# A change to a kernel

A Trainium2 kernel in Tile. Each change is traced through the code before it is run; then its result is given, and at the end why.

## The inputs

From the reference program:

~~~python
D_MODEL = 2048
BATCH = 1
SEQ = 256
DEPTH = 1
D_MIX = D_MODEL
D_MLSTM = D_MIX // 2
D_HGRN = D_MIX - D_MLSTM
M_HEADS = 4
M_DV = D_MLSTM // M_HEADS
M_DQK = M_DV // 2
H_HEADS = 8
H_DH = D_HGRN // H_HEADS
CONV_W = 4
CHUNK = 64
D_FF = int(math.ceil(8 * D_MODEL / 3 / 256)) * 256
N_MOD = 6
EPS = 1e-5
DEEPNORM_ALPHA = (2 * DEPTH) ** 0.25
DEEPNORM_BETA = (8 * DEPTH) ** -0.25
IN_COLS = (2 * M_HEADS * M_DQK,
           D_MLSTM,
           D_MLSTM,
           M_HEADS,
           M_HEADS,
           D_HGRN,
           D_HGRN,
           D_HGRN,
           D_HGRN)
D_IN = sum(IN_COLS)
SPLIT_IDX = tuple(int(s) for s in np.cumsum(IN_COLS)[:-1])
kernel_name = "hymba_mlstm_hgrn2_deepnorm_adaln"
_first_inputs = setup_inputs
_narrow_inputs = setup_inputs
~~~

The reference program's inputs, by name, type and shape:

~~~text
x: float32 [1, 256, 2048]
c: float32 [1, 2048]
w_mod: float32 [1, 2048, 12288]
b_mod: float32 [1, 12288]
w_in: float32 [1, 2048, 7176]
conv_w: float32 [1, 4, 1024]
conv_b: float32 [1, 1024]
b_igate: float32 [1, 4]
b_fgate: float32 [1, 4]
mlstm_norm_w: float32 [1, 1024]
hgrn_norm_w: float32 [1, 1024]
lb_logits: float32 [1, 1024]
w_out: float32 [1, 2048, 2048]
ln1_g: float32 [1, 2048]
ln1_b: float32 [1, 2048]
w_gate: float32 [1, 2048, 5632]
w_up: float32 [1, 2048, 5632]
w_down: float32 [1, 5632, 2048]
ln2_g: float32 [1, 2048]
ln2_b: float32 [1, 2048]
~~~

## The kernel

This version passes the check below. Parts that the changes do not touch are left out, as marked.

~~~python
import concourse.bass as bass
from concourse import mybir
F32 = mybir.dt.float32
F32R = mybir.dt.float32r
U8 = mybir.dt.uint8
AF = mybir.ActivationFunctionType
ALU = mybir.AluOpType
P = 128
T = 256
D = 2048
KT = D // P
DFF = 5632
FB = DFF // P
ALPHA = 2.0 ** 0.25
# ... lines 15 to 31 stand in the diff
        for c in range(2):
            plan.append((k, 1, SECT["fq"] + 1024 * c, 1024))
    def four(k0, s, c0):
        if s in "iv":
# ... lines 36 to 41 left out
    for s in ("v", "o"):
        for i in range(2):
            for g in range(NG):
                four(g * KG, s, SECT[s] + 512 * i)
    return plan
def build(nc, tc, d):
# ... lines 48 to 58 stand in the diff
        def A(dt=F32, n=2048, name="a"):
            cnt[0] += 1
            return big.tile([P, n], dt, tag="a", name=f"{name}{cnt[0]}")
        def M(n=1024, name="m"):
            cnt[0] += 1
            return med.tile([P, n], F32, tag="m", name=f"{name}{cnt[0]}")
        def ps():
            cnt[0] += 1
            return psp.tile([P, 512], F32, tag="ps", name=f"ps{cnt[0]}")
        def S(n, tag, p=P, bufs=None, dt=F32):
# ... lines 69 to 121 stand in the diff
            tt(lo, src, hi.bitcast(F32), ALU.subtract)
        def pair(n):
            return [A(F32R, name=f"{n}h{i}") for i in range(2)], [A(F32R, name=f"{n}l{i}") for i in range(2)]
        def kt(tiles, k):
            t = tiles[k // 8]
            return t[:, (k % 8) * T : (k % 8) * T + T]
# ... lines 128 to 137 left out
        def gA(banks, h, l, nk, n, uh, ul, k0, first, last):
            for t in range(2):
                o = banks[t][:, :n]
                for k in range(nk):
                    w = slice(k * n, k * n + n)
                    a = kt(uh, k0 + k)[:, t * P : t * P + P]
                    b = kt(ul, k0 + k)[:, t * P : t * P + P]
                    mm(o, a, h[:, w], start=first and k == 0, stop=False, skip_group_check=True)
# ... lines 146 to 154 stand in the diff
            if s == "fq":
                o = acc["q" if i < 4 else "f"][:, (i % 4) * 512 : (i % 4) * 512 + 512]
            elif s == "i":
                o = acc["i"][:, i[1] * 1024 + i[0] * 512 : i[1] * 1024 + i[0] * 512 + 512]
# ... lines 159 to 162 left out
            else:
                tt(o, b, o, ALU.add)
        wi = [0]
        def next_win():
            i = wi[0]
# ... lines 168 to 185 stand in the diff
            evac(0, "fq", i, fqb[i])
        def four(s, banks, k0, first, last):
            for c, (h, l) in enumerate(next_win()):
                if s in "iv":
                    gA(banks, h, l, 2, 512, uh, ul, k0 + 2 * c, first and c == 0, last and c == 1)
                else:
                    gB(banks[c : c + 1], h, l, 4, 256, uh, ul, k0, first, last)
                yield c
        def group_tile(g, s, i):
            banks = [ps(), ps()]
# ... lines 196 to 201 stand in the diff
        def full_k(s, i, out):
            banks = [ps(), ps()]
            for g in range(NG):
                for _ in four(s, banks, g * KG, g == 0, g == NG - 1):
                    yield
            for j, b in enumerate(banks):
# ... lines 208 to 224 stand in the diff
        lb, lnm = lbt[:, 16:24], lbt[:, 24:32]
        yy = {}
        def lower_bound():
            e, pr = lbt[:, 0:8], lbt[:, 8:16]
            tt(e, pc("lb", 0, 8), pc("lb", 0, 8), ALU.subtract)
            act(e, e, AF.Exp)
            nc.vector.reciprocal(pr, e)
            tt(pr, pr, e, ALU.mult)
            tt(lb, pr, pr, ALU.subtract)
            act(lnm, lb, AF.Ln, scale=-1.0, bias=1.0)
        def hgrn(hf):
            W = 1024
            hs = slice(hf * W, hf * W + W)
            q, f, gg, iv = acc["q"][:, hs], acc["f"][:, hs], acc["g"][:, hs], acc["i"]
# ... lines 239 to 242 left out
            ls = M(name="ls")
# ... lines 244 to 247 left out
            for h in range(4):
                sl = slice(h * T, h * T + T)
                act(t2[:, sl], t2[:, sl], AF.Ln, scale=lb[:, 4 * hf + h : 4 * hf + h + 1], bias=1.0)
            yield
            lf = M(name="lf")
            tt(lf, ls, t2, ALU.add)
# ... lines 254 to 269 stand in the diff
            cm = S(T, "cm", bufs=1)
            def blocks(l, r):
                o = ps()
                for i in range(8):
# ... lines 274 to 286 left out
            for li, c in enumerate(LEVELS):
# ... lines 288 to 292 left out
                tt(v(w, 0), v(kb, 0), ref, ALU.add)
                tt(v(w, 1), v(b, 1), ref, ALU.subtract)
                act(w, w, AF.Exp)
                tt(v(w, 1), v(w, 1), v(q, 1), ALU.mult)
# ... lines 297 to 319 stand in the diff
            c4 = lambda t: t.rearrange("p (h c t) -> p h c t", h=4, c=4)
            for c in range(3):
                tt(c4(ke)[:, :, c, :], c4(kb)[:, :, c, :], c4(b)[:, :, c, 63:64].broadcast_to([P, 4, 64]), ALU.add)
            act(c4(ke)[:, :, 0:3, :], c4(ke)[:, :, 0:3, :], AF.Exp)
            act(c4(qe)[:, :, 1:4, :], c4(b)[:, :, 1:4, :], AF.Exp)
            e3 = S(8, "eb").rearrange("p (h c) -> p h c", h=4)
            nc.vector.tensor_copy(e3, c4(qe)[:, :, 1:3, 63])
            tt(c4(qe)[:, :, 1:4, :], c4(qe)[:, :, 1:4, :], c4(q)[:, :, 1:4, :], ALU.mult)
            yield
            o = ps()
# ... lines 330 to 345 stand in the diff
                o = ps()
# ... lines 347 to 359 stand in the diff
                for j in range(2):
                    h = 2 * hp + j
                    stt(rs[:, j * T : j * T + T], rs[:, j * T : j * T + T], pc("hn", 4 * hf + h), gg[:, h * T : h * T + T], ALU.mult, ALU.mult)
# ... lines 363 to 397 stand in the diff
            stt(row(1), row(1), 0.0, row(2), ALU.min, ALU.subtract)
            nc.gpsimd.memset(row(3), 1.0)
            nc.vector.tensor_tensor_scan(row(4), row(3), row(1), 0.0, ALU.mult, ALU.add)
            tt(row(0), row(0), row(4), ALU.subtract)
            nc.vector.tensor_tensor_scan(row(5), row(3), row(0), 0.0, ALU.mult, ALU.max)
            tt(row(4), row(4), row(5), ALU.add)
            ts(row(6), row(5), -1.0, None, ALU.mult)
            act(row(7), row(4), AF.Exp, scale=-1.0)
            o = ps()
            for t in range(2):
# ... lines 408 to 552 stand in the diff
                act(rs, rs, AF.Exp, scale=-0.5)
                return mu, rs
        n1 = Norm(z, xa, lambda k: col(2, k), None)
# ... lines 556 to 590 stand in the diff
        n2 = None
        wd = 0
        for half in range(2):
# ... lines 594 to 600 stand in the diff
            j0 = 0
            if half == 0:
# ... lines 603 to 608 stand in the diff
                            wsl = slice(j * P, j * P + P)
# ... lines 610 to 617 stand in the diff
                bank = ps()
                for w in range(2):
                    o = bank[:, w * T : w * T + T]
                    for c, (h, l) in enumerate(wtile(d["wg2"][(half * HB + j - 8) * 2 + w])):
                        for k in range(8):
                            wsl = slice(k * P, k * P + P)
                            kk = 8 * c + k
                            mm(o, h[:, wsl], kt(u2h, kk), start=kk == 0 and w == 0, stop=False, skip_group_check=True)
# ... lines 626 to 655 stand in the diff
def lay(x, c, w_mod, b_mod, w_in, conv_w, conv_b, b_igate, b_fgate, mlstm_norm_w, hgrn_norm_w, lb_logits, w_out, ln1_g, ln1_b, w_gate, w_up, w_down, ln2_g, ln2_b):
    import numpy as np
    def tile(w, k0, nk, c0, n):
# ... lines 659 to 678 stand in the diff
    a["wd"] = np.stack([np.concatenate([tile(wd, 22 * half + k0, nk, j * P, 256)] + [np.zeros((P, 512), np.float32)] * (nk == 6), axis=1) for half in range(2) for j in range(0, KT, 2) for k0, nk in ((0, 8), (8, 8), (16, 6))])
    kc = np.zeros((P, NCST), np.float32)
    s = np.arange(P)
# ... lines 682 to 686 left out
    a["kc"] = kc
    mk = np.zeros((P, 160), np.float32)
    for i, cc in enumerate((1, 2, 4, 8, 16)):
# ... lines 690 to 695 stand in the diff
    import concourse.bacc as bacc
    import concourse.tile as tile
    from concourse.bass_utils import run_bass_kernel_spmd as run
# ... lines 699 to 707 left out
~~~

## The check

Each version is built for the chip and then run in the instruction-level simulator with its race detector on. The run must end, and the outputs must be finite and agree with the reference within bounds. A version can fail by a data race, a semaphore race, a deadlock, NaN or inf, wrong values, a read of memory that it has not written, or a refusal by the build. The simulator fills memory that was never written with NaN and refuses most reads of bytes that still belong to an earlier tile. Tile gives a tile its slot at its first write; tiles of one tag take their slots in the order in which the code first writes them, while other ready work may be reordered; a deadlock over slots is found when the kernel is built.

## Change 1, to the kernel above

~~~diff
--- before.py
+++ after.py
@@ -15,17 +15,21 @@
 EPS = 1e-5
 LEVELS = (2, 4, 8, 16, 32)
 SECT = {"fq": 3080, "qk": 0, "i": 5128, "g": 6152, "v": 1024, "o": 2048}
-GROUP_TILES = [("fq", 0), ("fq", 1), ("fq", 2), ("fq", 3), ("qk", 0), ("qk", 1), ("i", 0), ("i", 1), ("g", 0), ("g", 1)]
+GROUP_TILES = [("fq", 0), ("fq", 1), ("fq", 2), ("fq", 3), ("qk", 0), ("qk", 1), ("g", 0), ("g", 1), ("i", 0), ("i", 1)]
 NG = 4
 KG = KT // NG
 PK = {}
 _at = 0
-for _n, _w in (("bmod", 96), ("cw", 32), ("cb", 8), ("mn", 8), ("hn", 8), ("lb", 8), ("l1g", 16), ("l1b", 16), ("l2g", 16), ("l2b", 16), ("big", 1), ("bfg", 1)):
+for _n, _w in (("bmod", 96), ("cw", 32), ("cb", 8), ("mn", 8), ("hn", 8), ("lb", 8), ("l1g", 16), ("l1b", 16), ("l2g", 16), ("l2b", 16), ("big", 1), ("bfg", 1), ("c", 16)):
     PK[_n] = (_at, _at + _w)
     _at += _w
 NPK = _at
 CST = {"ident": (0, 128), "diag": (128, 160), "causal": (160, 544), "none": (544, 544)}
 NCST = 544
+PE_SECT = (2,)
+DVE_SECT = ()
+RATE = (1.2, 1.2, 1.2)
+CFG = dict(big=12, med=9, wr=5, mr=3, wh=3, wl=3, s5=3, t=4)
 def win_plan():
     plan = []
     for k in range(KG):
@@ -48,11 +52,12 @@
     from contextlib import ExitStack
     with ExitStack() as ctx:
         cst = ctx.enter_context(tc.tile_pool(name="cst", bufs=1))
-        wr = ctx.enter_context(tc.tile_pool(name="wr", bufs=3))
-        wh = ctx.enter_context(tc.tile_pool(name="wh", bufs=3))
-        wl = ctx.enter_context(tc.tile_pool(name="wl", bufs=3))
-        big = ctx.enter_context(tc.tile_pool(name="big", bufs=12))
-        med = ctx.enter_context(tc.tile_pool(name="med", bufs=9))
+        wr = ctx.enter_context(tc.tile_pool(name="wr", bufs=CFG["wr"]))
+        wh = ctx.enter_context(tc.tile_pool(name="wh", bufs=CFG["wh"]))
+        wl = ctx.enter_context(tc.tile_pool(name="wl", bufs=CFG["wl"]))
+        mr = ctx.enter_context(tc.tile_pool(name="mr", bufs=CFG["mr"]))
+        big = ctx.enter_context(tc.tile_pool(name="big", bufs=CFG["big"]))
+        med = ctx.enter_context(tc.tile_pool(name="med", bufs=CFG["med"]))
         sm = ctx.enter_context(tc.tile_pool(name="sm", bufs=2))
         psp = ctx.enter_context(tc.tile_pool(name="psp", bufs=8, space=bass.MemoryType.PSUM))
         cnt = [0]
@@ -69,53 +74,103 @@
             cnt[0] += 1
             kw = {} if bufs is None else {"bufs": bufs}
             return sm.tile([p, n], dt, tag=tag, name=f"{tag}{cnt[0]}", **kw)
+        sets = {AF.Exp: "natural_log_exp_and_others", AF.Ln: "natural_log_exp_and_others", AF.Silu: "silu_and_others", AF.Sigmoid: "sigmoid_and_others"}
+        table = {"set": None, "load": None, "used": []}
+        order = mybir.DependencyInfo(mybir.DependencyClass.NoSync, mybir.DependencyReason.DATA)
+        def use_set(f):
+            if table["set"] == sets[f]:
+                return
+            load = nc.scalar.preload_act_table_set(sets[f]).ins
+            for i in table["used"]:
+                tc.add_manual_dep(load, i.name, order, reason="table")
+            table.update(set=sets[f], load=load, used=[])
         def act(out, in_, f, **kw):
-            nc.scalar.activation(out, in_, f, **kw)
+            if f in sets:
+                use_set(f)
+            i = nc.scalar.activation(out, in_, f, **kw).ins
+            if f in sets:
+                tc.add_manual_dep(i, table["load"].name, order, reason="table")
+                table["used"].append(i)
         tt = nc.vector.tensor_tensor
         ts = nc.vector.tensor_scalar
         stt = nc.vector.scalar_tensor_tensor
         mm = nc.tensor.matmul
         cb = A(name="cb")
-        nc.sync.dma_start(cb, d["c"].broadcast_to([P, D]))
+        crow = M(name="crow")
+        nc.sync.dma_start(crow[0:1], d["c"][:, 0:1024])
+        nc.sync.dma_start(crow[64:65], d["c"][:, 1024:2048])
         pk = cst.tile([P, NPK], F32, name="pk")
         nc.sync.dma_start(pk, d["pk"])
         kc = cst.tile([P, NCST], F32, name="kc")
         mk = cst.tile([P, 160], U8, name="mk")
-        xT = [A(name="xT") for _ in range(2)]
         def pc(n, i=0, w=1):
             return pk[:, PK[n][0] + i : PK[n][0] + i + w]
         ident = kc[:, 0:128]
         eps = cst.tile([P, 1], F32, name="eps")
         nc.gpsimd.memset(eps, EPS)
         ones = {}
-        for n in (128, 256, 1024, 2048):
+        for n in (128, 256, 768, 2048):
             ones[n] = cst.tile([P, P], F32, name=f"ones{n}")
             nc.gpsimd.memset(ones[n], 1.0 / n)
         one = cst.tile([P, P], F32, name="one1")
         nc.gpsimd.memset(one, 1.0)
-        act(cb, cb, AF.Silu)
+        for i in range(4):
+            o = ps()
+            p0 = 64 * (i // 2)
+            mm(o, one[p0 : p0 + 1, :], crow[p0 : p0 + 1, 512 * (i % 2) : 512 * (i % 2) + 512], start=True, stop=True)
+            act(cb[:, 512 * i : 512 * i + 512], o, AF.Silu)
         init = cst.tile([P, 96], F32, name="init")
         nc.vector.tensor_copy(init, pc("bmod", 0, 96))
         for s in (1, 2, 4, 5):
-            ts(init[:, 16 * s : 16 * s + 16], pc("bmod", 16 * s, 16), 1.0, None, ALU.add) if s != 3 else None
+            ts(init[:, 16 * s : 16 * s + 16], pc("bmod", 16 * s, 16), 1.0, None, ALU.add)
+        ca = cst.tile([P, 16], F32, name="ca")
+        act(ca, pc("c", 0, 16), AF.Silu)
         modc = cst.tile([P, 96], F32, name="modc")
         def mod(j):
-            t = wr.tile([P, 2048], F32, tag="w", name=f"m{j}")
-            nc.sync.dma_start(t, d["wmod"][j])
-            nc.vector.tensor_tensor_reduce(t, t, cb, 1.0, init[:, j : j + 1], ALU.mult, ALU.add, modc[:, j : j + 1])
+            a = S(1, "ma", bufs=4)
+            for w in range(2):
+                t = mr.tile([P, 1024], F32, tag="m", name=f"m{j}_{w}")
+                nc.sync.dma_start(t, d["wmod"][2 * j + w])
+                i0, o = (init[:, j : j + 1], a) if w == 0 else (a, modc[:, j : j + 1])
+                nc.vector.tensor_tensor_reduce(t, t, cb[:, 1024 * w : 1024 * w + 1024], 1.0, i0, ALU.mult, ALU.add, o)
+                yield
+        def run(gen):
+            for _ in gen:
+                pass
+        def mod_pe(i, s):
+            acc = psp.tile([P, 512], F32, tag="ps", name=f"mp{s}")
+            for k in range(KT):
+                for w in range(2):
+                    t = mr.tile([P, 1024], F32, tag="m", name=f"mk{s}_{k}_{w}")
+                    nc.sync.dma_start(t, d["wmk"][2 * (KT * i + k) + w])
+                    for j in range(4):
+                        q = slice(32 * j, 32 * j + 32)
+                        mm(acc[q, T * w : T * w + T], ca[:, k : k + 1].broadcast_to([P, 32]), t[:, T * j : T * j + T], start=k == 0 and w == 0, stop=k == KT - 1, tile_position=(0, 32 * j), skip_group_check=True)
+                    if k < KT - 1 or w == 0:
+                        yield
+            row = S(512, "s5", bufs=CFG["s5"])
+            act(row, acc, AF.Copy)
+            o = ps()
+            for j in range(4):
+                nc.tensor.transpose(o[:, P * j : P * j + P], row[:, P * j : P * j + P], ident)
+            for w in range(2):
+                for e in range(2):
+                    c = slice(16 * s + 8 * w + e, 16 * s + 8 * w + 8, 2)
+                    a = P * (2 * w + e)
+                    tt(modc[:, c], o[:, a : a + P : 32], init[:, c], ALU.add)
+            yield
         def col(s, k):
             return modc[:, 16 * s + k : 16 * s + k + 1]
         def wtile(src, n=2048, cut=1024):
-            cnt[0] += 1
-            r = wr.tile([P, 2048], F32, tag="w", name=f"wr{cnt[0]}")
-            nc.sync.dma_start(r[:, :n], src)
             for a in range(0, n, cut):
                 m = min(cut, n - a)
                 cnt[0] += 1
+                r = wr.tile([P, 1024], F32, tag="w", name=f"wr{cnt[0]}")
+                nc.sync.dma_start(r[:, :m], src[a // cut][:, :m])
                 h = wh.tile([P, 1024], F32R, tag="h", name=f"wh{cnt[0]}")
-                act(h[:, :m], r[:, a : a + m], AF.Copy)
+                act(h[:, :m], r[:, :m], AF.Copy)
                 l = wl.tile([P, 1024], F32R, tag="l", name=f"wl{cnt[0]}")
-                tt(l[:, :m], r[:, a : a + m], h[:, :m].bitcast(F32), ALU.subtract)
+                tt(l[:, :m], r[:, :m], h[:, :m].bitcast(F32), ALU.subtract)
                 yield h, l
         def split(hi, lo, src):
             act(hi, src, AF.Copy)
@@ -146,9 +201,13 @@
                     mm(o, a, l[:, w], start=False, stop=False, skip_group_check=True)
                     mm(o, b, h[:, w], start=False, stop=last and k == nk - 1, skip_group_check=True)
         uh, ul = pair("u")
+        xt = {}
         def make_u(k):
-            u = S(T, "t", bufs=3)
-            ts(u, kt(xT, k), col(1, k), col(0, k), ALU.mult, ALU.add)
+            u = S(T, "t", bufs=CFG["t"])
+            if k % 4 == 0:
+                xt["t"] = M(name="xT")
+                nc.sync.dma_start(xt["t"], d["x"][k // 4])
+            act(u, xt["t"][:, (k % 4) * T : (k % 4) * T + T], AF.Identity, scale=col(1, k), bias=col(0, k))
             split(kt(uh, k), kt(ul, k), u)
         acc = {"q": A(name="q"), "f": A(name="f"), "i": A(name="i"), "g": A(name="g"), "qk": A(name="qk")}
         def evac(g, s, i, b):
@@ -168,18 +227,15 @@
             wi[0] += 1
             return wtile(d["win"][i])
         for k in range(KG):
-            mod(16 + k)
-            mod(k)
+            run(mod(16 + k))
+            run(mod(k))
+            make_u(k)
             if k == 0:
-                for i in range(2):
-                    nc.sync.dma_start(xT[i], d["x"][i])
+                fqb = [ps() for _ in range(8)]
                 nc.sync.dma_start(kc, d["kc"])
                 mf = M(160, name="mf")
                 nc.sync.dma_start(mf, d["mk"])
                 nc.vector.tensor_copy(mk, mf)
-            make_u(k)
-            if k == 0:
-                fqb = [ps() for _ in range(8)]
             for c, (h, l) in enumerate(next_win()):
                 gB(fqb[4 * c : 4 * c + 4], h, l, 1, 1024, uh, ul, k, k == 0, k == KG - 1)
         for i in range(8):
@@ -196,6 +252,7 @@
             for c in four(s, banks, g * KG, True, True):
                 if s != "i":
                     evac(g, s, 2 * i + c, banks[c])
+                yield
             if s == "i":
                 for j in range(2):
                     evac(g, s, (i, j), banks[j])
@@ -208,17 +265,31 @@
                 if s == "v":
                     act(out[:, j * 1024 + i * 512 : j * 1024 + i * 512 + 512], b, AF.Copy)
                 else:
-                    act(out[:, i * 1024 + j * 512 : i * 1024 + j * 512 + 512], b, AF.Sigmoid)
-        for g in range(NG):
-            mods = [] if g == NG - 1 else [m for k in range((g + 1) * KG, (g + 2) * KG) for m in (("m", 16 + k), ("m", k), ("u", k))]
+                    act(out[:, i * 1024 + j * 512 : i * 1024 + j * 512 + 512], b, AF.Copy)
+        def kgroup(g):
+            todo = []
+            if g < NG - 1:
+                for k in range((g + 1) * KG, (g + 2) * KG):
+                    todo += [mod(16 + k), mod(k), k]
             tiles = GROUP_TILES[4:] if g == 0 else GROUP_TILES
-            done = 0
-            for n, (s, i) in enumerate(tiles):
-                group_tile(g, s, i)
-                upto = len(mods) * (n + 1) // len(tiles)
-                for what, j in mods[done:upto]:
-                    mod(j) if what == "m" else make_u(j)
-                done = upto
+            n, done, total = 0, 0, 5 * KG if todo else 0
+            def more(upto):
+                nonlocal done
+                while done < upto:
+                    if isinstance(todo[0], int):
+                        make_u(todo.pop(0))
+                        done += 1
+                    elif next(todo[0], 0) is None:
+                        done += 1
+                    else:
+                        todo.pop(0)
+            for s, i in tiles:
+                for _ in group_tile(g, s, i):
+                    n += 1
+                    more(total * n // (2 * len(tiles)))
+                    yield s, i
+        for g in range(NG - 1):
+            run(kgroup(g))
         def v3(t, h=8):
             return t.rearrange("p (h t) -> p h t", h=h)
         lbt = S(32, "lbt", bufs=1)
@@ -254,16 +325,14 @@
             b = M(name="b")
             nc.vector.tensor_tensor_scan(b, rm, lf, 0.0, ALU.mult, ALU.add)
             yield
-            kb = M(name="kb")
-            tt(f, f, b, ALU.add)
             for h in range(4):
                 sl = slice(h * T, h * T + T)
-                stt(kb[:, sl], ls[:, sl], lnm[:, 4 * hf + h : 4 * hf + h + 1], f[:, sl], ALU.add, ALU.subtract)
-            act(q, q, AF.Silu)
+                stt(ls[:, sl], ls[:, sl], lnm[:, 4 * hf + h : 4 * hf + h + 1], f[:, sl], ALU.add, ALU.subtract)
+            kb = M(name="kb")
+            tt(kb, ls, b, ALU.subtract)
+            act(ls, ls, AF.Exp)
+            kk = ls
             yield
-            kk = M(name="kk")
-            tt(kk, kb, b, ALU.add)
-            act(kk, kk, AF.Exp)
             act(lf, lf, AF.Exp)
             tt(lf, q, lf, ALU.mult)
             yield
@@ -297,23 +366,25 @@
                 if c < 32:
                     merge(blocks(w, w), li + 1)
                     if c == 16:
-                        AT = sm.tile([P, 1536], F32, tag="at", name=f"AT{hf}", bufs=1)
-                        nc.gpsimd.memset(AT, 0.0)
-                        A4 = AT.rearrange("p (h s t) -> p h s t", h=4, s=3)
-                        c4 = cm.rearrange("p (h s t) -> p h s t", h=4, s=2)
-                        for j in range(4):
-                            pr = slice(32 * j, 32 * j + 32)
-                            act(A4[pr, :, 0:3:2, 32 * j : 32 * j + 32], c4[pr], AF.Copy)
+                        AT = [M(768, name="AT") for _ in range(2)]
+                        A4 = [t.rearrange("p (h s t) -> p h s t", h=2, s=3) for t in AT]
+                        c4 = cm.rearrange("p (g h s t) -> p g h s t", g=2, h=2, s=2)
+                        for e in range(2):
+                            nc.gpsimd.memset(AT[e], 0.0)
+                            for j in range(4):
+                                pr = slice(32 * j, 32 * j + 32)
+                                act(A4[e][pr, :, 0:3:2, 32 * j : 32 * j + 32], c4[pr, e], AF.Copy)
                 else:
                     o = ps()
                     for i in range(8):
                         for m in range(2):
                             a = i * P + 64 * m
                             mm(o[64 * m : 64 * m + 32, 32 * i : 32 * i + 32], w[:, a : a + 32], w[:, a + 32 : a + 64], start=True, stop=True, tile_position=(0, 64 * m), skip_group_check=True)
-                    o4 = o[:, :T].rearrange("p (h s t) -> p h s t", h=4, s=2)
+                    o4 = o[:, :T].rearrange("p (g h s t) -> p g h s t", g=2, h=2, s=2)
                     for m in range(2):
                         pr = slice(64 * m, 64 * m + 32)
-                        act(A4[pr, :, 0:3:2, 64 * m + 32 : 64 * m + 64], o4[pr], AF.Copy)
+                        for e in range(2):
+                            act(A4[e][pr, :, 0:3:2, 64 * m + 32 : 64 * m + 64], o4[pr, e], AF.Copy)
                 yield
             ke = M(name="ke")
             qe = M(name="qe")
@@ -330,16 +401,17 @@
             for i in range(8):
                 a = i * P
                 mm(o[0:64, 64 * i : 64 * i + 64], ke[:, a : a + 64], qe[:, a + 64 : a + 128], start=True, stop=True, skip_group_check=True)
-            act(A4[0:64, :, 0:3:2, 64:128], o[0:64].rearrange("p (h s t) -> p h s t", h=4, s=2), AF.Copy)
+            for e in range(2):
+                act(A4[e][0:64, :, 0:3:2, 64:128], o[0:64, T * e : T * e + T].rearrange("p (h s t) -> p h s t", h=2, s=2), AF.Copy)
             tt(c4(ke)[:, :, 0, :], c4(ke)[:, :, 0, :], e3[:, :, 0:1].broadcast_to([P, 4, 64]), ALU.mult)
             tt(c4(qe)[:, :, 3, :], c4(qe)[:, :, 3, :], e3[:, :, 1:2].broadcast_to([P, 4, 64]), ALU.mult)
             o = ps()
             for i in range(4):
                 a = i * T
                 mm(o[:, P * i : P * i + P], ke[:, a : a + P], qe[:, a + P : a + T], start=True, stop=True, skip_group_check=True)
-            act(A4[:, :, 1, :], o.rearrange("p (h t) -> p h t", h=4), AF.Copy)
+            for e in range(2):
+                act(A4[e][:, :, 1, :], o[:, T * e : T * e + T].rearrange("p (h t) -> p h t", h=2), AF.Copy)
             yield
-            act(gg, gg, AF.Silu)
             if hf == 0:
                 yy["h1"], yy["l1"] = A(F32R, name="yh"), A(F32R, name="yl")
             for hp in range(2):
@@ -347,13 +419,13 @@
                 for j in range(2):
                     h = 2 * hp + j
                     vc = (4 * hf + h) * P
-                    mm(o[:, j * T : j * T + T], iv[:, vc : vc + P], AT[:, h * 384 : h * 384 + 256], start=j == 0, stop=False, skip_group_check=True)
-                    mm(o[:, j * T + P : j * T + T], iv[:, 1024 + vc : 1024 + vc + P], AT[:, h * 384 + 256 : h * 384 + 384], start=False, stop=True, skip_group_check=True)
-                sq = S(512, "s5", bufs=3)
+                    mm(o[:, j * T : j * T + T], iv[:, vc : vc + P], AT[hp][:, j * 384 : j * 384 + 256], start=j == 0, stop=False, skip_group_check=True)
+                    mm(o[:, j * T + P : j * T + T], iv[:, 1024 + vc : 1024 + vc + P], AT[hp][:, j * 384 + 256 : j * 384 + 384], start=False, stop=True, skip_group_check=True)
+                sq = S(512, "s5", bufs=CFG["s5"])
                 act(sq, o, AF.Square)
                 m = ps()
                 mm(m, ones[128], sq, start=True, stop=True)
-                rs = S(512, "s5", bufs=3)
+                rs = S(512, "s5", bufs=CFG["s5"])
                 act(rs, m, AF.Ln, bias=eps)
                 act(rs, rs, AF.Exp, scale=-0.5)
                 tt(rs, o, rs, ALU.mult)
@@ -363,35 +435,23 @@
                 o = slice(hf * W + hp * 512, hf * W + hp * 512 + 512)
                 split(yy["h1"][:, o], yy["l1"][:, o], rs)
                 yield
-        V = A(name="v")
-        O = A(name="o")
         gt = {}
         def gates():
-            raw = M(128, name="wg")
+            raw = M(576, name="wg")
             nc.sync.dma_start(raw, d["wg"])
-            h = S(128, "wgh", bufs=1, dt=F32R)
-            l = S(128, "wgl", bufs=1, dt=F32R)
+            h = wh.tile([P, 1024], F32R, tag="h", name="wgh")[:, :576]
+            l = wl.tile([P, 1024], F32R, tag="l", name="wgl")[:, :576]
             split(h, l, raw)
-            g = S(16, "gtok", bufs=1)
-            for t in range(2):
-                o = ps()
-                gt_ = o[:, :8]
-                for k in range(KT):
-                    w = slice(8 * k, 8 * k + 8)
-                    a = kt(uh, k)[:, t * P : t * P + P]
-                    b = kt(ul, k)[:, t * P : t * P + P]
-                    mm(gt_, a, h[:, w], start=k == 0, stop=False, skip_group_check=True)
-                    mm(gt_, a, l[:, w], start=False, stop=False, skip_group_check=True)
-                    mm(gt_, b, h[:, w], start=False, stop=k == KT - 1, skip_group_check=True)
-                act(g[:, 8 * t : 8 * t + 8], gt_, AF.Copy)
             o = ps()
-            for t in range(2):
-                for w in range(2):
-                    nc.tensor.transpose(o[:4, w * T + t * P : w * T + t * P + P], g[:, 8 * t + 4 * w : 8 * t + 4 * w + 4], ident)
-            r = A(name="grow")[:4]
-            row = lambda i: r[:, i * T : i * T + T]
-            act(row(0), o[:4, 0:T], AF.Identity, bias=pc("big")[:4])
-            act(row(1), o[:4, T : 2 * T], AF.Identity, bias=pc("bfg")[:4])
+            for k in range(KT):
+                w = slice(36 * k, 36 * k + 36)
+                mm(o[:36, :T], h[:, w], kt(uh, k), start=k == 0, stop=False, skip_group_check=True)
+                mm(o[:36, :T], h[:, w], kt(ul, k), start=False, stop=False, skip_group_check=True)
+                mm(o[:36, :T], l[:, w], kt(uh, k), start=False, stop=k == KT - 1, skip_group_check=True)
+            r0, r1 = M(name="grow")[:4], M(name="grow")[:4]
+            row = lambda i: (r0 if i < 4 else r1)[:, (i % 4) * T : (i % 4) * T + T]
+            act(row(0), o[:4, :T], AF.Identity, bias=pc("big")[:4])
+            act(row(1), o[32:36, :T], AF.Identity, bias=pc("bfg")[32:36])
             act(row(2), row(1), AF.Abs)
             act(row(2), row(2), AF.Exp, scale=-1.0)
             act(row(2), row(2), AF.Ln, bias=1.0)
@@ -408,145 +468,201 @@
                 nc.tensor.transpose(o[:, 4 * t : 4 * t + 4], row(0)[:, t * P : t * P + P], ident[:4, :4])
             a = S(8, "acol", bufs=1)
             act(a, o[:, :8], AF.Copy)
-            gt["a"], gt["rows"] = a, r[:, 6 * T : 8 * T]
+            gt["a"], gt["rows"] = a, r1[:, 2 * T : 4 * T]
         def conv():
             x = acc["qk"]
-            y = A(name="cv")
             for b in range(8):
                 o = b * T
-                act(y[:, o : o + T], x[:, o : o + T], AF.Identity, scale=pc("cw", 24 + b), bias=pc("cb", b))
+                y = S(T, "t", bufs=CFG["t"])
+                act(y, x[:, o : o + T], AF.Identity, scale=pc("cw", 24 + b), bias=pc("cb", b))
                 for j in (2, 1, 0):
                     s = 3 - j
-                    stt(y[:, o + s : o + T], x[:, o : o + T - s], pc("cw", 8 * j + b), y[:, o + s : o + T], ALU.mult, ALU.add)
-                if b % 4 == 3:
+                    stt(y[:, s:], x[:, o : o + T - s], pc("cw", 8 * j + b), y[:, s:], ALU.mult, ALU.add)
+                act(x[:, o : o + T], y, AF.Silu)
+                if b % 2:
                     yield
-            act(y, y, AF.Silu)
-            gt["qk"] = y
-            yield
-        def mlstm():
-            qk = gt["qk"]
-            yy["h0"], yy["l0"] = A(F32R, name="yh"), A(F32R, name="yl")
+        def mlstm_p():
+            qk = acc["qk"]
+            gt["pr"] = A(name="pr")
             for h in range(4):
                 q = qk[:, h * T : h * T + T]
                 k = qk[:, 1024 + h * T : 1024 + h * T + T]
+                pr = gt["pr"][:, 384 * h : 384 * h + 384]
                 bm = ps()
-                mm(bm, ident[:4, h : h + 1].broadcast_to([4, P]), gt["rows"], start=True, stop=True)
-                pr = S(512, "s5", bufs=3)
+                mm(bm[:, :T], ident[:4, h : h + 1].broadcast_to([4, P]), gt["rows"][:, :T], start=True, stop=True)
                 tt(pr[:, 0:T], bm[:, 0:T], kc[:, 160 : 160 + T], ALU.add)
-                tt(pr[:, T : T + P], bm[:, P:T], kc[:, 160 + T : 160 + T + P], ALU.add)
+                tt(pr[:, T:], bm[:, P:T], kc[:, 160 + T : 160 + T + P], ALU.add)
                 act(pr[:, 0:T], pr[:, 0:T], AF.Exp, bias=gt["a"][:, h : h + 1])
-                act(pr[:, T : T + P], pr[:, T : T + P], AF.Exp, bias=gt["a"][:, 4 + h : 5 + h])
-                em = S(T, "t", bufs=3)
+                act(pr[:, T:], pr[:, T:], AF.Exp, bias=gt["a"][:, 4 + h : 5 + h])
                 s = ps()
                 mm(s[:, 0:T], k[:, 0:P], q, start=True, stop=True, skip_group_check=True)
                 mm(s[:, T : T + P], k[:, P:T], q[:, P:T], start=True, stop=True, skip_group_check=True)
-                stt(pr[:, :384], s[:, :384], P ** -0.5, pr[:, :384], ALU.mult, ALU.mult)
+                stt(pr, s[:, :384], P ** -0.5, pr, ALU.mult, ALU.mult)
                 yield
+        def b2(ap):
+            return ap.rearrange("p (o t) -> p o t", o=1).broadcast_to([P, 2, T])
+        def d3(t):
+            return t.rearrange("p (o t) -> p o t", o=2)
+        def mlstm_n():
+            gt["hm"] = A(name="hm")
+            for h in range(4):
+                pr = gt["pr"][:, 384 * h : 384 * h + 384]
+                hh = gt["hm"][:, 512 * h : 512 * h + 512]
                 dn = ps()
                 mm(dn[:, 0:T], one, pr[:, 0:T], start=True, stop=False, skip_group_check=True)
                 mm(dn[:, P:T], one, pr[:, T : T + P], start=False, stop=True, skip_group_check=True)
+                mm(dn[:, T:], ident[:4, h : h + 1].broadcast_to([4, P]), gt["rows"][:, T:], start=False, stop=True, skip_group_check=True)
                 nm = ps()
                 for j in range(2):
                     c = h * T + j * P
                     mm(nm[:, j * T : j * T + T], V[:, c : c + P], pr[:, 0:T], start=j == 0, stop=False, skip_group_check=True)
                     mm(nm[:, j * T + P : j * T + T], V[:, 1024 + c : 1024 + c + P], pr[:, T : T + P], start=False, stop=True, skip_group_check=True)
+                em = S(T, "t", bufs=CFG["t"])
                 act(em, dn[:, 0:T], AF.Abs)
-                tt(em, bm[:, T : 2 * T], em, ALU.max)
+                tt(em, dn[:, T:], em, ALU.max)
                 nc.vector.reciprocal(em, em)
-                hh = S(512, "s5", bufs=3)
-                b2 = lambda ap: ap.rearrange("p (o t) -> p o t", o=1).broadcast_to([P, 2, T])
-                d3 = lambda t: t.rearrange("p (o t) -> p o t", o=2)
                 tt(d3(hh), d3(nm), b2(em), ALU.mult)
+                yield
                 mu = ps()
                 mm(mu[:, :T], ones[256], hh[:, :T], start=True, stop=False, skip_group_check=True)
                 mm(mu[:, :T], ones[256], hh[:, T:], start=False, stop=True, skip_group_check=True)
                 tt(d3(hh), d3(hh), b2(mu[:, :T]), ALU.subtract)
-                sq = S(512, "s5", bufs=3)
+                sq = S(512, "s5", bufs=CFG["s5"])
                 act(sq, hh, AF.Square)
-                vr = ps()
-                mm(vr[:, :T], ones[256], sq[:, :T], start=True, stop=False, skip_group_check=True)
-                mm(vr[:, :T], ones[256], sq[:, T:], start=False, stop=True, skip_group_check=True)
-                rs = S(T, "t", bufs=3)
-                act(rs, vr[:, :T], AF.Ln, bias=eps)
+                mm(mu[:, T:], ones[256], sq[:, :T], start=False, stop=False, skip_group_check=True)
+                mm(mu[:, T:], ones[256], sq[:, T:], start=False, stop=True, skip_group_check=True)
+                rs = S(T, "t", bufs=CFG["t"])
+                act(rs, mu[:, T:], AF.Ln, bias=eps)
                 act(rs, rs, AF.Exp, scale=-0.5)
                 tt(d3(hh), d3(hh), b2(rs), ALU.mult)
-                for j in range(2):
-                    b = 2 * h + j
-                    stt(hh[:, j * T : j * T + T], hh[:, j * T : j * T + T], pc("mn", b), O[:, b * T : b * T + T], ALU.mult, ALU.mult)
-                o = slice(h * 512, h * 512 + 512)
-                split(yy["h0"][:, o], yy["l0"][:, o], hh)
                 yield
+        def mlstm_f():
+            yy["h0"], yy["l0"] = A(F32R, name="yh"), A(F32R, name="yl")
+            for b in range(8):
+                o = slice(b * T, b * T + T)
+                stt(gt["hm"][:, o], gt["hm"][:, o], pc("mn", b), O[:, o], ALU.mult, ALU.mult)
+                if b % 2:
+                    o = slice(b * T - T, b * T + T)
+                    split(yy["h0"][:, o], yy["l0"][:, o], gt["hm"][:, o])
         def step(gen):
             return next(gen, 0) is None
         from itertools import chain
+        gt["x"] = 0
         rm = M(name="rm")
         nc.gpsimd.memset(rm, 1.0)
         nc.gpsimd.memset(rm.rearrange("p (c t) -> p c t", t=64)[:, :, 0:1], 0.0)
-        lower_bound()
+        modq = chain(*[mod_pe(PE_SECT.index(s), s) if s in PE_SECT else chain(*[mod(16 * s + k) for k in range(16)]) for s in (2, 4)])
+        credit = [0.0]
+        def mods_some(a):
+            credit[0] += a
+            while credit[0] >= 1:
+                credit[0] -= 1
+                next(modq, 0)
         hg = chain(hgrn(0), hgrn(1))
-        cv = conv()
-        gates()
-        step(cv)
-        for s, out in (("v", V), ("o", O)):
-            for i in range(2):
-                for _ in full_k(s, i, out):
-                    step(hg)
-                    if s == "v":
-                        step(cv)
-        while step(cv):
+        def ml_early():
+            yield from mlstm_p()
+        me = ml_early()
+        for s, i in kgroup(NG - 1):
+            mods_some(RATE[0])
+            if s == "qk" and "silu" not in gt:
+                gt["silu"] = 1
+                act(acc["q"], acc["q"], AF.Silu)
+                lower_bound()
+                gates()
+            if s in ("qk", "g"):
+                step(hg)
+            if s == "i":
+                if "silu" in gt:
+                    del gt["silu"]
+                    for _ in conv():
+                        pass
+                    act(acc["g"], acc["g"], AF.Silu)
+                step(hg)
+                step(me)
+        V = A(name="v")
+        for i in range(2):
+            for _ in full_k("v", i, V):
+                step(hg)
+                step(me)
+                mods_some(RATE[1])
+        while step(me):
             pass
+        mn = mlstm_n()
+        O = A(name="o")
+        for i in range(2):
+            for _ in full_k("o", i, O):
+                step(hg)
+                step(mn)
+                mods_some(RATE[1])
         while step(hg):
             pass
+        while step(mn):
+            pass
+        act(O, O, AF.Sigmoid)
+        use_set(AF.Exp)
+        mlstm_f()
         wo = [0]
         def next_wo():
             i = wo[0]
             wo[0] += 1
             return wtile(d["wo"][i])
         xa = [A(name="xa") for _ in range(2)]
-        for i in range(2):
-            nc.sync.dma_start(xa[i], d["x"][i])
-            act(xa[i], xa[i], AF.Copy, scale=ALPHA)
-        ml = mlstm()
-        mods = [m for s in (2, 3, 4) for m in range(16 * s, 16 * s + 16)]
+        for i in range(4):
+            o = xa[i // 2][:, 1024 * (i % 2) : 1024 * (i % 2) + 1024]
+            nc.sync.dma_start(o, d["x"][i])
+            act(o, o, AF.Copy, scale=ALPHA)
         z = [A(name="z") for _ in range(2)]
         def b8(ap, n=8):
             return ap.rearrange("p (o t) -> p o t", o=1).broadcast_to([P, n, T])
         class Norm:
             def __init__(self, z, base, gcol, sqb):
                 self.z, self.base, self.gcol, self.sqb = z, base, gcol, sqb
-                self.ss = self.mu = None
+                self.todo = []
                 self.n = 0
             def put(self, b, bank):
                 for j in range(2):
                     o = kt(self.z, b + j)
                     stt(o, bank[:, j * T : j * T + T], self.gcol(b + j), kt(self.base, b + j), ALU.mult, ALU.add)
-                if b + 2 == 8:
-                    s = ps()
-                    for k in range(8):
-                        mm(s[:, :T], ones[1024], kt(self.z, k), start=k == 0, stop=k == 7, skip_group_check=True)
-                    sh = S(T, "nsh", bufs=1)
-                    act(sh, s[:, :T], AF.Copy)
-                    tt(v3(self.z[0]), v3(self.z[0]), b8(sh), ALU.subtract)
-                    tt(v3(self.base[1]), v3(self.base[1]), b8(sh), ALU.subtract)
+                if b == 4:
+                    self.todo.append(self.shift)
+                if b == 6:
+                    self.shifted()
                     for k in range(0, 8, 2):
-                        self.square(k)
-                    self.mu = ps()
+                        self.todo.append(lambda k=k: self.sums(k))
                 if b >= 8:
-                    self.square(b)
+                    self.todo.append(lambda: self.sums(b))
+            def tick(self):
+                for f in self.todo:
+                    f()
+                self.todo = []
+            def shift(self):
+                s = ps()
+                for k in range(6):
+                    mm(s[:, :T], ones[768], kt(self.z, k), start=k == 0, stop=k == 5, skip_group_check=True)
+                self.sh = M(T, name="nsh")
+                act(self.sh, s[:, :T], AF.Copy)
+            def shifted(self):
+                for t in (self.z[0], self.base[1]):
+                    for i in range(0, 2048, 512):
+                        v = v3(t[:, i : i + 512], 2)
+                        tt(v, v, b8(self.sh, 2), ALU.subtract)
+            def sums(self, b):
+                if b == 0:
+                    self.mu, self.ss = ps(), ps()
+                if b >= 6:
                     for j in range(2):
-                        mm(self.mu[:, :T], ones[2048], kt(self.z, b + j), start=b + j == 8, stop=b + j == 15, skip_group_check=True)
+                        mm(self.mu[:, :T], ones[2048], kt(self.z, b + j), start=b + j == 6, stop=b + j == 15, skip_group_check=True)
+                self.square(b)
             def square(self, k):
-                q = S(512, "s5", bufs=3)
+                q = S(512, "s5", bufs=CFG["s5"])
                 act(q, self.z[k // 8][:, (k % 8) * T : (k % 8) * T + 512], AF.Square)
-                if self.ss is None:
-                    self.ss = ps()
                 for j in range(2):
                     mm(self.ss[:, :T], ones[2048], q[:, j * T : j * T + T], start=self.n == 0, stop=self.n == 15, skip_group_check=True)
                     self.n += 1
             def done(self):
-                mu = S(T, "nmu", bufs=1)
+                mu = M(T, name="nmu")
                 act(mu, self.mu[:, :T], AF.Copy)
-                rs = S(T, "nrs", bufs=1)
+                rs = M(T, name="nrs")
                 act(rs, self.mu[:, :T], AF.Square)
                 tt(rs, self.ss[:, :T], rs, ALU.subtract)
                 act(rs, rs, AF.Ln, bias=eps)
@@ -556,35 +672,32 @@
         for half in range(2):
             banks = [ps() for _ in range(4)]
             for part in range(2):
-                if part == 1 and half == 0:
-                    while step(ml):
-                        pass
                 for c in range(4):
                     for w, (h, l) in enumerate(next_wo()):
                         gB([banks[c]], h, l, 4, 256, [yy[f"h{1 - part}"]], [yy[f"l{1 - part}"]], 4 * w, part == 0 and w == 0, part == 1 and w == 1)
-                    if part == 0 and half == 0:
-                        step(ml)
-                        step(ml)
-                    for _ in range(3):
-                        if mods:
-                            mod(mods.pop(0))
+                        mods_some(RATE[2])
+                    n1.tick()
                     if part == 1:
                         n1.put(half * 8 + c * 2, banks[c])
+        run(modq)
+        n1.tick()
         mu, rs = n1.done()
+        use_set(AF.Silu)
         u2h, u2l = pair("w")
         sc = cst.tile([P, 64], F32, name="sc")
         Ac, Bc, Ag, Ab = (sc[:, 16 * i : 16 * i + 16] for i in range(4))
         tt(Ac, pc("l1g", 0, 16), modc[:, 64:80], ALU.mult)
         tt(Bc, pc("l1b", 0, 16), modc[:, 64:80], ALU.mult)
-        tt(Bc, Bc, modc[:, 48:64], ALU.add)
+        tt(init[:, 48:64], init[:, 48:64], Bc, ALU.add)
         ts(Ag, pc("l1g", 0, 16), ALPHA, None, ALU.mult)
         ts(Ab, pc("l1b", 0, 16), ALPHA, None, ALU.mult)
-        for k in range(KT):
+        def make_u2(k):
+            run(mod(48 + k))
             zk = kt(z, k)
             tt(zk, zk, mu, ALU.subtract)
             tt(zk, zk, rs, ALU.mult)
-            u = S(T, "t", bufs=3)
-            act(u, zk, AF.Identity, scale=Ac[:, k : k + 1], bias=Bc[:, k : k + 1])
+            u = S(T, "t", bufs=CFG["t"])
+            act(u, zk, AF.Identity, scale=Ac[:, k : k + 1], bias=col(3, k))
             split(kt(u2h, k), kt(u2l, k), u)
         HB = FB // 2
         mods = list(range(80, 96))
@@ -594,7 +707,7 @@
             hh = [A(F32R, name="hh") for _ in range(3)]
             hl = [A(F32R, name="hl") for _ in range(3)]
             def swi(j, bank):
-                s = S(T, "t", bufs=3)
+                s = S(T, "t", bufs=CFG["t"])
                 act(s, bank[:, 0:T], AF.Silu)
                 tt(s, s, bank[:, T : 2 * T], ALU.mult)
                 split(kt(hh, j), kt(hl, j), s)
@@ -603,6 +716,7 @@
                 j0 = 8
                 banks = [ps() for _ in range(8)]
                 for k in range(KT):
+                    make_u2(k)
                     for w, (h, l) in enumerate(wtile(d["wf"][k])):
                         for j in range(8):
                             o = banks[j][:, w * T : w * T + T]
@@ -610,8 +724,6 @@
                             mm(o, h[:, wsl], kt(u2h, k), start=k == 0 and w == 0, stop=False, skip_group_check=True)
                             mm(o, h[:, wsl], kt(u2l, k), start=False, stop=False, skip_group_check=True)
                             mm(o, l[:, wsl], kt(u2h, k), start=False, stop=k == KT - 1, skip_group_check=True)
-                    if mods:
-                        mod(mods.pop(0))
                 for j in range(8):
                     swi(j, banks[j])
             for j in range(j0, HB):
@@ -626,30 +738,35 @@
                             mm(o, h[:, wsl], kt(u2l, kk), start=False, stop=False, skip_group_check=True)
                             mm(o, l[:, wsl], kt(u2h, kk), start=False, stop=kk == KT - 1, skip_group_check=True)
                 swi(j, bank)
+                if mods:
+                    run(mod(mods.pop(0)))
                 if half == 0 and j < 16:
                     for k in (2 * j - 16, 2 * j - 15):
                         ts(kt(z, k), kt(z, k), Ag[:, k : k + 1], Ab[:, k : k + 1], ALU.mult, ALU.add)
             if half:
+                use_set(AF.Exp)
                 n2 = Norm(z, z, lambda k: col(5, k), None)
             for b in range(0, KT, 2):
                 bank = ps()
                 for k0, nk in ((0, 8), (8, 8), (16, 6)):
-                    for c, (h, l) in enumerate(wtile(d["wd"][wd][:, : nk * 256], nk * 256)):
+                    for c, (h, l) in enumerate(wtile(d["wd"][wd], nk * 256)):
                         m = min(4, nk - 4 * c)
                         gB([bank], h, l, m, 256, hh, hl, k0 + 4 * c, k0 + c == 0, k0 + 4 * c + m == HB)
                     wd += 1
                 if half:
+                    n2.tick()
                     n2.put(b, bank)
                 else:
                     for j in range(2):
                         stt(kt(z, b + j), bank[:, j * T : j * T + T], col(5, b + j), kt(z, b + j), ALU.mult, ALU.add)
+        n2.tick()
         mu, rs = n2.done()
         for k in range(0, KT, 2):
             zz = z[k // 8][:, (k % 8) * T : (k % 8) * T + 512]
             z3 = zz.rearrange("p (o t) -> p o t", o=2)
             tt(z3, z3, b8(mu, 2), ALU.subtract)
             tt(z3, z3, b8(rs, 2), ALU.mult)
-            o = S(512, "s5", bufs=3)
+            o = S(512, "s5", bufs=CFG["s5"])
             for j in range(2):
                 act(o[:, j * T : j * T + T], zz[:, j * T : j * T + T], AF.Identity, scale=pc("l2g", k + j), bias=pc("l2b", k + j))
             nc.sync.dma_start(d["out"][:, k * T : k * T + 512], o)
@@ -659,20 +776,22 @@
         return w[k0 * P : (k0 + nk) * P, c0 : c0 + n].reshape(nk, P, n).transpose(1, 0, 2).reshape(P, nk * n)
     def cols(v):
         return v.reshape(-1, P).T
-    def few(v):
-        return np.concatenate([v.reshape(-1, 1), np.zeros((P - v.size, 1), np.float32)])
+    def few(v, at):
+        return np.concatenate([np.zeros((at, 1), np.float32), v.reshape(-1, 1), np.zeros((P - at - v.size, 1), np.float32)])
     wm, wi, wo, wg, wu, wd = w_mod[0], w_in[0], w_out[0], w_gate[0], w_up[0], w_down[0]
     a = {}
     a["c"] = c.reshape(1, D)
-    a["wmod"] = np.ascontiguousarray(wm.T).reshape(96, P, D)
-    a["x"] = x[0].T.reshape(2, 8, P, T).transpose(0, 2, 1, 3).reshape(2, P, 2048)
+    a["wmod"] = np.ascontiguousarray(wm.T).reshape(96, P, 2, 1024).transpose(0, 2, 1, 3).reshape(192, P, 1024)
+    a["wmk"] = np.concatenate([wm[:, s * D : s * D + D].reshape(KT, P, 2, 1024).transpose(0, 2, 1, 3).reshape(2 * KT, P, 1024) for s in PE_SECT] or [wm[:1, :1].reshape(1, 1, 1)])
+    a["x"] = x[0].T.reshape(4, 4, P, T).transpose(0, 2, 1, 3).reshape(4, P, 1024)
     a["pk"] = np.concatenate(
-        [cols(b_mod), cols(conv_w), cols(conv_b), cols(mlstm_norm_w), cols(hgrn_norm_w), cols(lb_logits), cols(ln1_g), cols(ln1_b), cols(ln2_g), cols(ln2_b), few(b_igate), few(b_fgate)],
+        [cols(b_mod), cols(conv_w), cols(conv_b), cols(mlstm_norm_w), cols(hgrn_norm_w), cols(lb_logits), cols(ln1_g), cols(ln1_b), cols(ln2_g), cols(ln2_b), few(b_igate, 0), few(b_fgate, 32), cols(c)],
         axis=1,
     )
     pl = win_plan()
     a["win"] = np.stack([np.concatenate([tile(wi, *p), tile(wi, *q)], axis=1) for p, q in zip(pl[::2], pl[1::2])])
-    a["wg"] = tile(wi, 0, KT, 3072, 8)
+    z = np.zeros((D, 28), np.float32)
+    a["wg"] = tile(np.concatenate([wi[:, 3072:3076], z, wi[:, 3076:3080]], axis=1), 0, KT, 0, 36)
     a["wo"] = np.stack([tile(wo, 8 - 8 * part, 8, 1024 * half + 256 * i, 256) for half in range(2) for part in range(2) for i in range(4)])
     a["wf"] = np.stack([np.concatenate([tile(wg, k, 1, 0, 1024), tile(wu, k, 1, 0, 1024)], axis=1) for k in range(KT)])
     a["wg2"] = np.stack([tile(w, 0, KT, j * P, P) for j in range(8, FB) for w in (wg, wu)])
@@ -690,6 +809,8 @@
         ss, t = (s % 32)[:, None], np.arange(32)[None, :]
         mk[:, 32 * i : 32 * i + 32] = (ss // (2 * cc) == t // (2 * cc)) & (ss % (2 * cc) < cc) & (t % (2 * cc) >= cc)
     a["mk"] = mk
+    for k in ("win", "wo", "wf", "wg2", "wd"):
+        a[k] = a[k].reshape(-1, P, 2, 1024).transpose(0, 2, 1, 3)
     return {k: np.ascontiguousarray(v) for k, v in a.items()}
 def kernel(**inputs):
     import numpy as np
~~~

### Trace

1. Hunks in order.
- Constants: `g` tiles move ahead of `i`; `pk` gains 16 columns; `CFG` sets wr=5, mr=3, big=12, med=9, t=4.
- Pools: new pool `mr`; `wr` tiles become [128,1024].
- Activation-table preloads with NoSync edges; `cb` built by K=1 matmuls from `crow`; `mod` is a two-yield generator; new `mod_pe`.
- `make_u` loads x into `med` tiles; `kgroup` is a generator.
- `hgrn`: `kk = ls`, `AT` becomes two `med` tiles, the Silu calls move out.
- `gates`: one 36-column stationary; `conv` in place; mLSTM split into `mlstm_p`, `mlstm_n`, `mlstm_f` with new big tiles `pr`, `hm`.
- Driver loop interleaves these; `Norm` defers its sums.
- FFN: `make_u2` runs `mod(48 + k)`; mods 80..95 move from the `wf` loop to after `swi(j, bank)`.
- `lay`: matching layouts.

2. Does SBUF still fit? Bytes per partition: wr 20480, wh 12288, wl 12288, mr 12288, big 98304, med 36864, sum 192512. Printed `sm` tags: s5 6144, t 4096, cm 1024, and ma, eb, lbt, acol about 400, sum about 11660. `cst`: pk 242×4=968, kc 2176, mk 160, eps 4, five ones 2560, init 384, ca 64, modc 384, sc 256, sum 6956. Total about 211130 against roughly 212992 (208 KiB). The same sum for the passing version: large pools 184320, `sm` about 20800 (at 6144, wgh and wgl 1024, three Norm tags 3072, t 3072, s5 6144, cm 1024), `cst` about 6830, total near 211950. The new version is smaller.

3. `cb`: trips i=0,1 read partition 0, trips i=2,3 read partition 64; both rows are written by the two DMAs. Each trip takes its own `ps()`, so the two row tiles never share a bank.

4. `mod_pe`, s=2. Do the four `start=True` matmuls erase each other? The Trainium skill, "PSUM — Partial Sum Buffer", states that the first-matmul flag clears bits only in the quadrants written. Each j owns one quadrant; w=1, k=0 finds clear bits and overwrites columns 256..511. `acc[32j.., 256w+t]` holds column 1024w+256j+t. After the transpose of block 2w+e, `o[:, a : a + P : 32]` picks j=0..3, giving k=8w+2j+e, which equals slice `c`. The layout agrees.

5. Is `modq` drained in time? It has 32 yields for s=2 and 32 for s=4. Credits before the `wo` loop: (20+16+16)×1.2=62, so columns 32..47 precede `n1.put`, and `run(modq)` precedes `Ac`.

6. `kgroup`: 5 units per k, total 20; n reaches `2 * len(tiles)`, so every `make_u` of group g+1 is traced inside group g. `gates()` runs in group 3 with all 16 k present.

7. Is `acc["i"]` read early? The printed yields put the first `iv` read at step 12 or later; some `hgrn` lines are left out. Step 12 falls in tile ("i",1), and hf=0 reads columns below 512 and 1024..1535, evacuated at the end of ("i",0). `acc["g"]` gets its Silu at the first `i` yield, ahead of that. `conv` overwrites block b only after its three `stt` reads.

8. `dn[:, T:]` and `mu[:, T:]` use `start=False` after a `start=True` in the same bank cleared the bits on all 128 partitions: the first write overwrites. In `gates`, `o[32:36]` is read with a bias on partitions 32..35, where `few(b_fgate, 32)` places it. On a 36-column float32r stationary or a ScalarE output on other partitions than its input, the Trainium skill does not say; this stays open.

9. Tag `a` in the mixer, 12 slots. cb, uh×2, ul×2, acc×5 make 10; `pr` 11; `h1` 12; `l1` takes the slot of `qk`, free after the fourth `step(me)`. `V` is first written after step 20, when hgrn(1) has passed its printed read of `f`. `hm` and `O` follow the release of q, g, i. At `n1` the live set is at most cb, h1, l1, hm, O, h0, l0, xa×2, z×2 = 11. This phase fits by the printed lines.

10. Who writes `col(5, ·)` before half 0 reads it? `mods = list(range(80, 96))`, HB = 44/2 = 22. The pop now sits in `for j in range(j0, HB)` with j0=8: j=8 runs mod(80), j=15 mod(87), j=21 mod(93). That is 14 trips. mod(94) and mod(95) run in half 1 at j=0 and j=1. Half 0, b=14, executes `stt(kt(z, b + j), bank[...], col(5, b + j), ...)` on `modc[:, 94]` and `modc[:, 95]`. `mod_pe` writes only 32..47. These two columns are read unwritten, and the later writes must wait for this read as write-after-read.

11. Tag `a` in the FFN. `mod` reads `cb`, so `cb` now lives until mod(95). In the passing version all 16 mods ran in the `wf` loop, and z×2, u2h×2, u2l×2, hh×3, hl×3 filled exactly 12 slots. Now at j=16, `split(kt(hh, 16), kt(hl, 16), s)` first writes hh[2] and hl[2]: cb 1, z 3, u2 7, hh[0], hl[0], hh[1], hl[1] 11, hh[2] 12, hl[2] 13.

12. Can reordering free a slot?
- `cb`: its release needs mod(94) and mod(95), whose writes to `modc` wait for the b=14 `stt` of step 10. That `stt` reads a bank accumulated with k0=16, which reads hl[2]. The cycle closes: hl[2] → slot of cb → mod(95) → `stt` → matmul → hl[2].
- hh[0], hl[0], hh[1], hl[1]: read by every b up to 14. Weight tiles of tags h and l are first written in code order with 3 slots; the two k0=16 chunks of b=0 and the first of b=2 fill them and cannot be released without hl[2].
- u2: read through the j loop of half 1, whose weights queue behind the same slots.
- z: read until the output.
No slot is ever released.

13. Remaining places. `Norm`: the shift is the mean of k=0..5, so `mu` summing k=6..15 over 2048 is the full mean; `shifted` at b=6 follows the `tick` that ran `shift`. `init[:, 48:64]` gets `Bc` before `mod(48 + k)`, so `col(3, k)` carries the old bias. `wtile` with n=1536 takes `src[0]` whole and `src[1][:, :512]`, matching the reshape.

14. Weighing. Two faults are certain on every schedule: the unwritten `modc[:, 94:96]` read and the thirteenth tile of tag `a`. The slot cycle is found at build time, before the simulator could meet the read. An operand refusal from step 8 would come earlier but rests on nothing printed. The forecast is a deadlock over the `big` pool at hl[2].

Verdict before the run: it deadlocks (chance of passing: 2 in 100).

### Result

The version deadlocked.

~~~text
DeadlockException: Deadlock detected!
Tile hl478_5996 (needed by I-8418, InstTensorTensor from kernel.py::177) is waiting for a slot of tag 'a' of pool 'big' (bufs=12); all of that tag's slots are held by cb1_82, hh473_5991, hh474_5992, hh475_5993, hl476_5994, hl477_5995, wh0469_5981, wh1470_5982, wl0471_5983, wl1472_5984, z412_4919, z413_4920.
Tile t648_8946 (needed by I-8947, InstActivation from kernel.py::90) is waiting for a slot of tag 't' of pool 'sm' (bufs=4); all of that tag's slots are held by t620_8414, t627_8547, t634_8680, t641_8813.
Tile wh670_9415 (needed by I-9416, InstActivation from kernel.py::90) is waiting for a slot of tag 'h' of pool 'wh' (bufs=3); all of that tag's slots are held by wh662_9214, wh663_9244, wh669_9385.
Tile wr676_9554 (needed by I-9555, InstDMACopy from kernel.py::169) is waiting for a slot of tag 'w' of pool 'wr' (bufs=5); all of that tag's slots are held by wr670_9413, wr672_9434, wr673_9464, wr674_9494, wr675_9524.
If the tiles on a line above must be live at the same time, raise bufs= for their tag or give some of them another tag.
  line 824, in kernel: with tile.TileContext(nc) as tc:
~~~

## Trying a fix

Steps 10 to 12 found it: the first line's `hl478` is the thirteenth tile of tag `a`, with `cb1` among the twelve holders; the lines for `t`, `h` and `w` queue behind it. All sixteen mods must precede j=16, so two per trip are needed over j=8 to 15.

~~~diff
--- before.py
+++ after.py
@@ -739,6 +739,7 @@
                             mm(o, l[:, wsl], kt(u2h, kk), start=False, stop=kk == KT - 1, skip_group_check=True)
                 swi(j, bank)
-                if mods:
-                    run(mod(mods.pop(0)))
+                for _ in range(2):
+                    if mods:
+                        run(mod(mods.pop(0)))
                 if half == 0 and j < 16:
                     for k in (2 * j - 16, 2 * j - 15):
~~~

Trips j=8 to 15 now run mod(80) to mod(95), so `cb` has its last reader before j=16 first writes hh[2] and hl[2], and z, u2, hh and hl fill exactly twelve slots. `modc[:, 80:96]` is complete before half 0 reads `col(5, b + j)`. No tile or byte is added. The risk is a fault that the build stop hid, such as the partition-shifted read in `gates`, since no version with these layouts has been simulated. Chance of passing: 82 in 100.

The patched version passed the check.

The run confirms that `cb` frees its slot in time and that the patched version has no other fault that the check finds; the patched version was not run on a chip. This is a cure, and it also mends step 10's unwritten read. The spread of one mod per trip is given up, so j=16 to 21 carry none. "must precede j=16" and "two per trip are needed" are too strong: by step 12 only mods 94 and 95, left until half 1, close the cycle.

## Why change 1 failed

The deciding rule comes from the code and the message: the pool has `bufs=12`, and a slot returns only after the last access to its tile. A reader of `cb` that cannot run before `hl[2]` is written therefore holds one slot too many, and by step 12's cycle mod(94) and mod(95) are such readers. In the passing kernel all 16 mods ran in the `wf` loop, ahead of the j loop, so `cb` was free before the third `hh` and `hl` tiles were written.

On a chip. The build stops while the instructions are being ordered, so no program exists and nothing reaches a chip.

The trace in hindsight. Steps 11 and 12 decided it.

Step 12's detail on the weight slots also matches the message. Each trip of the j loop advances `cnt` by 7, from `t620` at j = 16 to `t648` at j = 20. Counted on, `wh662` and `wh663` are the two k0 = 16 chunks of b = 0, `wh669` is the first k0 = 16 chunk of b = 2, and `wh670` waits behind them. The trace did not mention the four `t` slots, held by j = 16 to 19: the `split` of j = 16 cannot write `hl[2]`, and the later three need the same tile.

Step 10's unwritten read was never reached in the failing version, because the build stopped first; the patched version lacks it. The patched version keeps the `gates` lines, so step 8's doubts close for build and simulator only, and SBUF fits. Steps 7 and 9 rested partly on left-out `hgrn` lines.

To carry over. When a change moves a queue of deferred calls into a loop with another trip count, count the trips against the queue length, and recount the live tiles of each tag that those calls read, above all where the tag was already full.
